# A change to a kernel

A Trainium2 kernel in raw Bass. Each change is traced through the code before it is run; then its result is given, and at the end why.

## The inputs

From the reference program:

~~~python
D_MODEL = 1024
BATCH = 1
SEQ = 256
DEPTH = 2
D_MIX = 2 * D_MODEL
SSD_WIDTH = D_MIX // 2
SSD_HEAD_DIM = 64
SSD_HEADS = SSD_WIDTH // SSD_HEAD_DIM
SSD_GROUPS = 2
SSD_STATE = 64
SSD_CONV = 4
SSD_CHUNK = 128
D_XBC = SSD_WIDTH + 2 * SSD_GROUPS * SSD_STATE
D_SSD_IN = SSD_WIDTH + D_XBC + SSD_HEADS
MLSTM_WIDTH = D_MIX // 4
MLSTM_HEAD_DIM = 128
MLSTM_HEADS = MLSTM_WIDTH // MLSTM_HEAD_DIM
MLSTM_CONV = 4
MLSTM_CHUNK = 128
D_MLSTM_IN = 2 * MLSTM_WIDTH + 2 * MLSTM_HEADS
RWKV_WIDTH = D_MIX // 4
RWKV_HEAD_DIM = 64
RWKV_HEADS = RWKV_WIDTH // RWKV_HEAD_DIM
RWKV_DECAY_RANK = 64
RWKV_AAA_RANK = 64
RWKV_GATE_RANK = 128
D_RWKV_IN = 3 * RWKV_WIDTH + RWKV_DECAY_RANK + RWKV_AAA_RANK + RWKV_GATE_RANK
D_IN = D_SSD_IN + D_MLSTM_IN + D_RWKV_IN
D_FF = 2816
FFN_HALF = 0.5
EPS = 1e-6
RWKV_GN_EPS = 64e-5
_first_inputs = first_inputs
_narrow_inputs = first_inputs
CTX_LEN = 256
GRID_W = 64
N_MIXERS = 2
FFN_DIM = 2816
N_FOURIER_GROUPS = 4
RET_HEADS = 4
N_MOD = 9
def setup_inputs(seed=0):
    out = dict(first_inputs(seed))
    for name, value in second_inputs(seed + 1).items():
        if name != "x":
            out[name + "_2"] = value
    return out
def setup_inputs(seed=0):
    import zlib
    import numpy as np
    out = dict(_drawn_inputs(seed))
    spreads = {}
    factors = {'ctx_2': 7.327,
     'c_ctx_2': 6.366,
     'ada_b_2': 8.0,
     'norm_g_2': 8.0,
     'final_g_2': 7.871,
     'four_b_2': 64.0,
     'ret_decay_2': 7.111}
    for name, (base, spread) in spreads.items():
        noise = np.random.default_rng([zlib.crc32(name.encode()), seed]).standard_normal(out[name].shape)
        drawn = base * np.exp(spread * noise) if base else spread * noise
        out[name] = jnp.asarray(drawn.astype(out[name].dtype))
    for name, factor in factors.items():
        out[name] = (out[name] * factor).astype(out[name].dtype)
    return out
~~~

## The kernel

This version passes the check below. Parts that the changes do not touch are left out, as marked.

~~~python
from contextlib import ExitStack
import numpy as np
import concourse.bass as bass
from concourse import mybir
F32 = mybir.dt.float32
F32R = mybir.dt.float32r
ALU = mybir.AluOpType
ACT = mybir.ActivationFunctionType
AX = mybir.AxisListType.X
P = 128
DECAY = float(np.exp(-0.5))
COLS1 = [("n1", 8), ("nm", 8), ("n2", 8), ("cw", 56), ("cb", 14), ("sn", 8), ("mn", 4), ("mu", 14),
# ... lines 13 to 17 left out
ROWS = 27648
END = 229248
LINE = 128
# ... lines 21 to 23 left out
        self.sem, self.n, self.at, self.counting = sem, 0, {}, True
# ... lines 25 to 50 left out
        self.eng, self.chained, self.seen, self.before = eng or Counting(), chained, {}, None
# ... lines 52 to 63 left out
        self.before = part.line.sem, part.line.n
# ... lines 65 to 83 left out
class Map:
    def __init__(self, nc, at, over=""):
        self.nc, self.at, self.name = nc, at, over
# ... lines 87 to 93 left out
    def split(self, name, *shape):
        return self.take(name + "_h", *shape, dt=F32R), self.take(name + "_l", *shape, dt=F32R)
class Core:
    def __init__(self, nc, A, ctx):
        self.nc, self.A, self.ctx = nc, A, ctx
        self.lines, self.stages, self.order, self.opening = {}, {}, [], {}
        m = Map(nc, (nc.sbuf_base + LINE - 1) // LINE * LINE)
        at = [m.at + 8192 * i for i in range(5)] + [END - 8192 * (2 + i) for i in range(RAW - 5)]
        m.at = at[4] + 8192
# ... lines 103 to 118 left out
        m.at = (m.at + LINE) // 256 * 256 + LINE
        self.free, self.end = m.at + LINE // 2, END
# ... lines 121 to 142 left out
    def at(self, offset, name, *shape):
        return Map(self.nc, self.free + offset).take(name, *shape)
    def split(self, offset, name, *shape):
        return Map(self.nc, self.free + offset).split(name, *shape)
# ... lines 147 to 149 left out
        at = l * NCOL1
# ... lines 151 to 229 left out
        before = self.hislot[w][1]
# ... lines 231 to 240 left out
        for src, width, s, _, i, _, before in self.tiles:
# ... lines 242 to 252 left out
    def run(self, name, e, split=None):
        going = {}
        for pos, which in enumerate(self.order):
# ... lines 256 to 258 left out
            for w in self.early[pos] if split else ():
                split(e, w)
            next(going[which], None)
            for w in self.late[pos] if split else ():
                split(e, w)
class Stage:
    phases, his, places, since, tail, spare, his_first, near, hold = 1, 0, 0, (), 1, None, 0, 5, {}
    def __init__(self, K, kind, who, after=()):
        self.K, self.after, self.tiles, self.mine, self.last_of = K, after, {}, [], {}
# ... lines 268 to 290 left out
        K, A = self.K, self.K.A
# ... lines 292 to 301 left out
        K, A = self.K, self.K.A
# ... lines 303 to 334 left out
        K = self.K
# ... lines 336 to 352 left out
    def __init__(self, K, who, before, rows, hs, xs, o, scale, bias=None, mod=None, turn=None):
        super().__init__(K, "norm", who)
        self.before, self.rows, self.hs, self.scale, self.bias, self.mod = before, rows, hs, scale, bias, mod
# ... lines 356 to 363 left out
        at = 2 * (j % 4) if len(self.rows) == 2 else 2 + 2 * (j % 3)
# ... lines 365 to 372 left out
        K = self.K
# ... lines 374 to 451 left out
        K, at = self.K, 8 * (3 * j + 1)
# ... lines 453 to 474 left out
        K = self.K
# ... lines 476 to 490 left out
        K = self.K
# ... lines 492 to 511 left out
class Gated:
    def __init__(self, gates, rows, rot):
        self.gates, self.rows, self.rot = gates, rows, rot
    def vector(self, v, s, k, t, h, bank):
        c = slice(h * 512, (h + 1) * 512)
        o = self.rot[:, h, :]
# ... lines 518 to 536 left out
class Ffn(Stage):
    def __init__(self, K, who, norm, finish, gu, down, parts, nt, rot, hf):
# ... lines 539 to 541 left out
        self.rot, self.hf, self.tail, self.loads = rot, hf, nt, ()
# ... lines 543 to 565 left out
        at = 4 * (k % 2) + 2 * (j % 2)
# ... lines 567 to 573 left out
    def tensor(self, p):
        K, nt, N, hs, hf = self.K, self.nt, 128 * self.nt, self.norm.hs, self.hf
        self.enter(p)
        n, J = 0, 0
        for k, count in enumerate(self.parts):
# ... lines 579 to 598 left out
            for group in self.groups[k]:
# ... lines 600 to 605 left out
                for at, ((i, chunk), t) in enumerate(order):
# ... lines 607 to 612 left out
                    for h in range(2):
                        c = slice(h * 512, (h + 1) * 512)
                        x = mm3(p, self.back(k, t, h)[:, :], hf[0][:, j, rows], hf[1][:, j, rows], wh[:, c], wl[:, c],
# ... lines 616 to 627 left out
    def scalar(self, a):
        N = 128 * self.nt
# ... lines 630 to 633 left out
        for k, count in enumerate(self.parts):
            for j in range(count):
                s = self.rot[:, J % 3, :]
# ... lines 637 to 644 left out
                a().activation(self.hf[0][:, j, 0:N], s, ACT.Copy).then_inc(*a.mark(self.ac, "hi", J))
# ... lines 646 to 654 left out
    def vector(self, v):
        N = 128 * self.nt
        self.enter(v)
        J = 0
        for k, count in enumerate(self.parts):
            for j in range(count):
                s = self.rot[:, J % 3, :]
# ... lines 662 to 665 left out
                v().tensor_tensor(self.hf[1][:, j, 0:N], s, self.hf[0][:, j, 0:N].bitcast(F32),
# ... lines 667 to 678 left out
class RowNorm(Stage):
    phases = 2
    def __init__(self, K, who, before, gain, junk, src, result=None, ctx=None):
        super().__init__(K, "rows", who)
        self.before, self.gain, self.junk, self.src, self.result, self.ctx = before, gain, junk, src, result, ctx
# ... lines 684 to 693 left out
        K = self.K
# ... lines 695 to 709 left out
        K = self.K
# ... lines 711 to 730 left out
class Mixer:
    def __init__(self, K, l):
# ... lines 733 to 738 left out
        self.hx = m.split(who + "hx", 8, 256)
        self.gl = m.take(who + "gl", 256)
        assert m.at == K.free + ROWS
# ... lines 742 to 746 left out
        self.ys = out.split("ys", 16, 256)
# ... lines 748 to 780 left out
        xt, zt = (Map(K.nc, first + i).split(who + f"ys{i}", 4, 256) for i in (0, 8192))
# ... lines 782 to 810 left out
        A, l, small = self.K.A, self.l, self.M.small
# ... lines 812 to 816 left out
        K = self.K
# ... lines 818 to 829 left out
        K, us = self.K, self.M.us
# ... lines 831 to 853 left out
        K, M, ps = self.K, self.M, self.K.ps
        t1, A, D = M.t[1], self.ac, self.dv
# ... lines 856 to 906 left out
        K, M, l, ps = self.K, self.M, self.l, self.K.ps
# ... lines 908 to 943 left out
        K, M, l, ps = self.K, self.M, self.l, self.K.ps
# ... lines 945 to 1008 left out
        K, M, ps = self.K, self.M, self.K.ps
        E, D, A, G = self.pe, self.dv, self.ac, self.po
# ... lines 1011 to 1089 left out
        K, M, ps = self.K, self.M, self.K.ps
# ... lines 1091 to 1114 left out
        K, M, ps, D = self.K, self.M, self.K.ps, self.dv
# ... lines 1116 to 1164 left out
        K, M, G = self.K, self.M, self.po
# ... lines 1166 to 1196 left out
        K, M, ps, E, D = self.K, self.M, self.K.ps, self.pe, self.dv
# ... lines 1198 to 1281 left out
        K, M, l, ps, E, D = self.K, self.M, self.l, self.K.ps, self.pe, self.dv
# ... lines 1283 to 1339 left out
        K, M, E, hx = self.K, self.M, self.pe, self.M.hx
# ... lines 1341 to 1390 left out
        K, M, E = self.K, self.M, self.rest.pe
# ... lines 1392 to 1429 left out
        K, M, D = self.K, self.M, self.dv
# ... lines 1431 to 1452 left out
        v().tensor_scalar(M.nA, M.nA, -1.0, None, ALU.mult).then_inc(*v.mark(D, "A"))
# ... lines 1454 to 1488 left out
        K, M, ps, E, D, A = self.K, self.M, self.K.ps, self.pe, self.dv, self.ac
# ... lines 1490 to 1570 left out
        K, M, ps, E, D, A = self.K, self.M, self.K.ps, self.pe, self.dv, self.ac
# ... lines 1572 to 1610 left out
        K, M, ps, E, D, A = self.K, self.M, self.K.ps, self.pe, self.dv, self.ac
# ... lines 1612 to 1659 left out
        K, M, T, g, q = self.K, self.M, n // 4, n // 2 % 2, n % 2
# ... lines 1661 to 1679 left out
        K, M = self.K, self.M
# ... lines 1681 to 1714 left out
        K, M, ps, E, D, A = self.K, self.M, self.K.ps, self.pe, self.dv, self.ac
# ... lines 1716 to 1801 left out
        K, M, ps, E, D, A = self.K, self.M, self.K.ps, self.pe, self.dv, self.ac
# ... lines 1803 to 1866 left out
        K, M, ps, E, D, A = self.K, self.M, self.K.ps, self.pe, self.dv, self.ac
# ... lines 1868 to 1966 left out
        K = self.K
# ... lines 1968 to 2022 left out
        K, ys = self.K, self.ys
# ... lines 2024 to 2076 left out
class Fourier(Stage):
    his, phases, places, tail = 2, 15, 7, 4
    def __init__(self, K, who, before, l, rows, finish):
        super().__init__(K, "four", who)
        self.before, self.l, self.rows, self.finish = before, l, rows, finish
        self.Z, self.fs = K.at(0, "fZ", 2, 4, 257), K.split(16384, "fs", 8, 512)
        self.wx, self.d2, self.mid = K.at(67584, "fwx", 1024), K.at(63488, "fd2", 2, 512), K.at(71680, "fmid", 256)
        self.wxs = [Map(K.nc, K.free + at).take(f"fwx{at}", 1024, dt=F32R) for at in (12288, 67584)]
        self.hT, self.rot, self.d1 = K.at(72704, "fhT", 8, 256), K.at(80896, "frot", 2, 512), K.at(84992, "fd1", 2, 257)
        self.sines, self.fx = K.at(87104, "fsin", 2, 256), K.split(98304, "fx", 512)
# ... lines 2087 to 2101 left out
        K, E = self.K, self.pe
# ... lines 2103 to 2159 left out
    def scalar(self, a):
        K, E, A, l = self.K, self.pe, self.ac, self.l
# ... lines 2162 to 2165 left out
        for s in range(2):
            for i in range(21):
# ... lines 2168 to 2180 left out
                elif i >= 16:
# ... lines 2182 to 2188 left out
                    if g:
                        a.wait_ge(*self.dv["e", n - 1])
                        a().activation(self.fs[0][:, 2 * g - 2:2 * g, half(s)], self.rot[:, (g - 1) % 2, :].rearrange(
# ... lines 2192 to 2219 left out
    def vector(self, v):
        K, E, D, l = self.K, self.pe, self.dv, self.l
# ... lines 2222 to 2226 left out
        for s in range(2):
            for i in range(21):
                n = 21 * s + i
                if self.mine_dve(n):
# ... lines 2231 to 2237 left out
                    elif i < 20:
                        g = i - 16
                        u, sines, o = self.bank(n)[:, 0:256], self.sines[:, g % 2, :], self.rot[:, g % 2, :]
# ... lines 2241 to 2271 left out
    def low(self, v, s, g):
        fs = (ALL, slice(2 * g, 2 * g + 2), half(s))
        v.wait_ge(*self.ac["hi", s, g])
        v().tensor_tensor(self.fs[1][fs], self.rot[:, g % 2, :].rearrange("p (a b) -> p a b", a=2),
# ... lines 2276 to 2317 left out
        K, hs = self.K, self.norm.hs
# ... lines 2319 to 2335 left out
        K, hs, D, A, n = self.K, self.norm.hs, self.dv, self.ac, 6 * h + first + kh
# ... lines 2337 to 2350 left out
        K, ps, E, D, A = self.K, self.K.ps, self.pe, self.dv, self.ac
# ... lines 2352 to 2394 left out
        K, ps, E, D, A, C = self.K, self.K.ps, self.pe, self.dv, self.ac, self.K.A
# ... lines 2396 to 2436 left out
        K, ps, E, D, A = self.K, self.K.ps, self.pe, self.dv, self.ac
# ... lines 2438 to 2462 left out
                                  ALU.mult).then_inc(*v.mark(D, "w", h, q))
            yield
            for t in range(2):
                v.wait_ge(*E["y", h, t])
                v().tensor_copy(y[:, t, :], ps[5 + t][:, :]).then_inc(*v.mark(D, "y", h, t))
            v().tensor_reduce(self.mu, y, AX, ALU.add).then_inc(*v.mark(D, "sum", h))
            v().tensor_scalar(self.mu, self.mu, 1.0 / 512, None, ALU.mult).then_inc(*v.mark(D, "mu", h))
            for t in range(2):
                v().tensor_scalar(y[:, t, :], y[:, t, :], self.mu[:, t:t + 1], None,
                                  ALU.subtract).then_inc(*v.mark(D, "yc", h, t))
            yield
            v.wait_ge(*self.po["r", h])
            for t in range(2):
                v.wait_ge(*A["g", h, t])
                v().scalar_tensor_tensor(out=y[:, t, :], in0=y[:, t, :], scalar=self.va[:, t:t + 1], in1=self.g[:, t, :],
                                         op0=ALU.mult, op1=ALU.mult).then_inc(*v.mark(D, "yn", h, t))
            yield
            yield
    def gpsimd(self, g):
        va = self.va
        self.enter(g)
        yield
        yield
        for h in range(4):
            for _ in range(4):
                yield
            g.wait_ge(*self.ac["sq", h, 1])
            g().tensor_scalar(va, va, 1.0 / 512, 1e-6, ALU.mult, ALU.add).then_inc(*g.mark(self.po, "ms", h))
            g().tensor_tensor(va, va, self.K.st[:, 500:501].broadcast_to([P, 2]), ALU.pow).then_inc(*g.mark(self.po, "r", h))
            yield
            yield
def network(K):
    A, order, stages = K.A, K.order, K.stages
    filled, rows_of = [0], []
    def put(name, stage):
        stages[name], stage.key = stage, name
        return stage
    def run(s):
        order.append(s.key)
    def fill(n=1):
        for _ in range(n):
            if filled[0] < Ada.phases:
                filled[0] += 1
                run(K.ada)
    def fill_to(tiles):
        while filled[0] < min(4 * tiles, Ada.phases):
            fill()
    def ffn(s, gates=(), late=0):
        gates = list(gates)
        for k, count in enumerate(s.parts):
            for j in range(count):
                run(s)
                if s.nt == 4:
                    fill(4)
                elif filled[0] or j > 3:
                    fill()
                if gates and j >= late:
                    run(gates.pop(0))
            for g in s.groups[k]:
                if len(g) == 1:
                    for _ in range(s.nt if g == s.groups[k][-1] else 1):
                        run(s)
                    if s.nt == 2:
                        fill(2)
    def join(s, *norms):
        norm = norms[-1]
        for t in range(s.tail):
            run(s)
            if len(norms) > 1:
                if t:
                    run(norm)
                run(norms[0])
            elif s.tail < 4 or t:
                run(norm)
        if s.tail == 4 or len(norms) > 1:
            run(norm)
        run(norm)
    def first(l, which, before, since=()):
        name, gain = f"f{which}{l}", "n1" if which == 1 else "n2"
        norm = put(name + "n", Norm(K, name + "n", [before], K.xa, K.split(8192, name + "hs", 8, 256),
# ... lines 2543 to 2549 stand in the diff
            for _ in range(3):
                run(norm)
            run(setup)
        else:
            join(before, norm)
        if (l, which) != (1, 2):
            ffn(s)
        return s
    def mixers(l, before):
        M = Mixer(K, l)
        norm = put(f"mn{l}", Norm(K, f"mn{l}", [before], K.xa, M.hx, K.at(ROWS, f"mn{l}xs", 2, 1024),
                                  K.at(ROWS + 8192, f"mn{l}no", 3, 512), lambda c, s: K.col(l, "nm", c)))
        norm.idle = 0, 14
        prw = put(f"prw{l}", ProjRw(K, l, M, norm))
        prep = put(f"prep{l}", Prep(K, l, M, prw))
        inv = put(f"inv{l}", Inv(K, l, M, prep))
        scan = put(f"scan{l}", Scan(K, l, M, inv))
        rest = put(f"rest{l}", Rest(K, l, M, norm, prep))
        ev = put(f"rout{l}", RestOut(K, l, M, rest, inv))
        ssd = put(f"ssd{l}", Ssd(K, l, M, scan, ev))
        ml = put(f"ml{l}", Mlstm(K, l, M, scan, ev, ssd))
        out = put(f"out{l}", MixOut(K, f"out{l}", M, rest, scan, ssd, ml, A["w_out"][l], Whole(K.xa)))
        def beside(s, *counts):
            for n in counts:
                run(s)
                for i in range(n):
                    run(rest)
        def conv(n=1):
            for _ in range(n):
                run(ev)
        join(before, norm)
        for _ in range(prw.phases):
            run(prw)
        for i in range(4):
            run(rest)
        beside(prep, 0, 4, 6, 6, 2, 4, 2, 0)
        beside(inv, 1, 1)
        conv()
        beside(inv, 1, 1)
        conv()
        beside(inv, 1, 2)
        conv()
        beside(inv, 1, 2)
        conv()
        beside(inv, 1, 1)
        conv()
        beside(inv, 1, 1)
        conv()
        beside(inv, 1, 2)
        conv()
        beside(inv, 2, 1)
        conv()
        beside(inv, 1, 1)
        for i in range(2):
            beside(inv, 1)
            conv()
            beside(inv, 1)
        beside(inv, 1, 1, 1)
        conv()
        beside(inv, 2, 2)
        conv()
        beside(inv, 3)
        beside(scan, 4)
        conv()
        beside(scan, 4)
        conv(2)
        beside(scan, 6)
        conv(7)
        beside(scan, 3, 3, 4, 4)
        conv()
        for i in range(10):
            run(rest)
        beside(scan, 10)
        conv(2)
        for s in "osmsmsmsmsmsmsmsmsmsmsmsmsmsmsmsmomomomomoo":
            run({"s": ssd, "m": ml, "o": out}[s])
        return out, [ssd, ml]
    def half_ffn(l, j, nt, parts, rows, before, xs, o, hs, gb, rot, fin, hf, spare, turn=None):
        name, N = f"half{l}{j}", 128 * nt
        gb = K.at(gb, name + "gb", nt // 2, 1024)
        hs = [Map(K.nc, K.free + at).take(f"{name}hs{i}", 8, N, dt=F32R) for i, at in enumerate(hs)]
        hf = [Map(K.nc, K.free + at - LINE // 2).take(f"{name}hf{i}", max(parts), N, dt=F32R) for i, at in enumerate(hf)]
        norm = put(name + "n", Norm(K, name + "n", [before], rows[:nt], hs, K.at(xs, name + "xs", nt, 1024),
                                    K.at(o, name + "no", 3, 512), lambda c, v: K.sct[:, c, v:v + 1],
                                    lambda c, v: K.mods[:, l, 24 * j + c, v:v + 1], (l, j), turn))
        if j == 0:
            rows_of.append(put(f"grow{l}", GateRows(K, l, norm, 6)))
        gates = put(name + "g", Gates(K, name + "g", [norm], rows_of[l], j, nt // 2, gb))
        s = put(name, Ffn(K, name, norm, Gated(gates, rows, K.at(fin, name + "fin", 2, 512)), A["ffn_gu_2"][l, j // 2],
                          A["ffn_w_down_2"][l, j // 2], parts, nt, K.at(rot, name + "rot", 3, N), hf))
        if spare:
            s.spare = Map(K.nc, K.free + spare).take(name + "hi", 2048, dt=F32R)
        return norm, [rows_of[l]] * (0 if j else 2) + [gates], s
    setup = put("set", Setup(K))
    K.setup, K.ada = setup, put("ada", Ada(K, setup))
    run(setup)
    K.opening = {0: 3, 1: 4}
    ct = Map(K.nc, K.end - 8192).take("ct", 2, 1024)
    both = K.xa + [ct[:, t, :] for t in range(2)]
    s = setup
# ... lines 2650 to 2656 stand in the diff
                                 (ROWS, 50176), 16384, [2, 3, 0, 1])
    norm.idle = 0, 30
    ffn(s, [norm, norm], late=8)
    fill_to(36)
    join(s, rows1, norm)
    ffn(half, gates)
    gb, rot = K.at(49152, "four_gb", 2, 1024), K.at(59392, "four_fin", 2, 512)
    gates = put("fourgates", Gates(K, "fourg", [half], rows_of[0], 1, 2, gb))
    four = put("four", Fourier(K, "four", half, 0, both, Gated(gates, both, rot)))
    for s in (half, half, four, half, half, four, gates, four, four, four, four, four, four):
        run(s)
    for _ in range(3):
        run(four)
    norm, gates, half = half_ffn(0, 2, 4, [11, 11], both, four, 0, 16384, (45056, 61440), 90112, 77824, 83968, (0, 22528),
                                 90112)
    norm.idle = 0, 17
    join(four, norm)
    ffn(half, gates)
    fill_to(72)
    before = half
    norm, gates, half = half_ffn(1, 0, 4, [11, 11], both, before, 45056, 61440, (0, 16384), 90112, 32768, 38912,
                                 (45056, 67584), 69632)
    norm.idle = 0, 22
    join(before, norm)
    ffn(half, gates)
    yT, hs = K.at(8192, "retyT", 16, 256), K.split(24576, "reths", 8, 512)
    m = Map(K.nc, K.free + 57344)
    norm = put("retn", Norm(K, "retn", [half], both, hs, K.at(8192, "retxs", 4, 1024), K.at(57344, "retno", 3, 512),
                            lambda c, v: K.sct[:, c, v:v + 1], lambda c, v: K.mods[:, 1, 24 + c, v:v + 1], (1, 1)))
    ret = put("ret", Ret(K, "ret", norm, yT, ct, m))
    ret.spare = K.area().take("rethi", 2048, dt=F32R)
    assert m.at <= K.end - 2 * 8192, (m.at, K.end - 2 * 8192)
    ys = K.split(24576, "ys", 16, 256)
    gb, rot = K.at(57344, "retgb", 1, 1024), K.at(63488, "retfin", 2, 512)
    gates = put("retgates", Gates(K, "retg", [ret], rows_of[1], 1, 1, gb))
    rout = put("retout", Out(K, "retout", [ret], A["ret_w_out_2"][0], yT, ys, Gated(gates, K.xa, rot), 6))
    norm.idle = 0, 22
    join(half, norm)
    for _ in range(ret.phases):
        run(ret)
    for q in range(rout.phases - rout.tail):
        run(rout)
        if q < 1:
            run(gates)
    norm, gates, half = half_ffn(1, 2, 2, [22], K.xa, rout, 8192, 16384, (53248, 61440), 69632, 79872, 75776, (8192, 30720),
                                 None)
    half.since = [ret]
    norm.idle = 0, 21
    join(rout, norm)
    ffn(half, gates)
    K.final = put("rows2", RowNorm(K, "rows2", [half], K.at(83968, "fg", 1024), K.at(53248, "junk2", 2, 1024), A["final_g_2"],
                                   K.out))
    half.loads = [K.final]
    for _ in range(half.tail):
        run(half)
        run(K.final)
def build(nc, A, out):
    with ExitStack() as ctx:
        K = Core(nc, A, ctx)
        K.out = out
        network(K)
        K.plan()
        for name in ("pe", "ac", "dv", "po"):
            program(K, name, None)
        K.start_over()
        block = ctx.enter_context(nc.Block())
        @block.sync
        def _(eng):
            sp = Engine(eng, False)
            K.setup.sync(sp)
            K.fetch(sp)
            K.final.store(sp)
        @block.tensor
        def _(eng):
            program(K, "pe", eng)
        @block.scalar
        def _(eng):
            program(K, "ac", eng)
        @block.vector
        def _(eng):
# ... lines 2737 to 2775 left out
def layout(x):
# ... lines 2777 to 2809 left out
    for n in ("x", "mlstm_wq", "mlstm_wk", "mlstm_wv", "rwkv_w_up", "rwkv_a_up", "rwkv_g_up", "w_out", "ctx_2",
              "final_norm", "final_g_2", "ret_w_out_2"):
# ... lines 2812 to 2840 left out
    arrays, A = {}, {}
# ... lines 2842 to 2844 left out
        A[name] = nc.dram_tensor("in_" + name, a.shape, mybir.dt.from_np(a.dtype), kind="ExternalInput").ap()
# ... lines 2846 to 2849 left out
~~~

## The check

Each version is built for the chip and then run in the instruction-level simulator with its race detector on. The run must end, and the outputs must be finite and agree with the reference within bounds. A version can fail by a data race, a semaphore race, a deadlock, NaN or inf, wrong values, a read of memory that it has not written, or a refusal by the build. The simulator fills memory that was never written with NaN and refuses most reads of bytes that still belong to an earlier tile. The race detector takes semaphore waits and drains, with what follows from them, as order. Queue order serves between TensorE's matmuls and transposes, except in the row-tile case below; on another engine it does not order a compute instruction's write after an earlier compute instruction's read, whatever the distance. It also counts as data races, when nothing orders them, two engines on one PSUM bank and 32-partition quadrant, reads included; two matmuls from different row tiles of one tiling mode into one bank and quadrant; and two Pool instructions in which different Q7 cores both read or both write the same 16 partitions, the cores being counted from each operand's start partition. A wait on an engine's compute instruction covers its earlier compute instructions. Most reads of SBUF or PSUM bytes last written under another tensor's name are refused, padding included.

## Change 1, to the kernel above

~~~diff
--- before.py
+++ after.py
@@ -2543,7 +2543,7 @@
                                     K.at(ROWS, name + "xs", 2, 1024), K.at(ROWS + 8192, name + "no", 3, 512),
                                     lambda c, s: K.col(l, gain, c)))
         s = put(name, Ffn(K, name, norm, Half(K.xa), A[f"ffn{which}_w_gate_up"][l], A[f"ffn{which}_w_down"][l], [22], 2,
-                          K.at(8192 + 16384, name + "rot", 3, 256), K.split(ROWS + 16384 + LINE // 2, name + "hf", 22, 256)))
+                          K.at(8192 + 16384, name + "rot", 3, 256), K.split(ROWS + 16384 - LINE // 2, name + "hf", 22, 256)))
         s.since = since
         norm.idle = None if before is setup else (0, 15) if which == 1 else (4, 15)
         if before is setup:
@@ -2650,7 +2650,7 @@
     for l in range(2):
         s = first(l, 1, s)
         s = first(l, 2, *mixers(l, s))
-    rows1 = put("rows1", RowNorm(K, "rows1", [s], K.at(89088 + LINE // 2, "fn", 1024), K.at(ROWS, "junk1", 2, 1024), A["final_norm"],
+    rows1 = put("rows1", RowNorm(K, "rows1", [s], K.at(89088, "fn", 1024), K.at(ROWS, "junk1", 2, 1024), A["final_norm"],
                                  None, ct))
     s.loads = [rows1]
     norm, gates, half = half_ffn(0, 0, 4, [11, 11], both, rows1, ROWS, ROWS + 16384, (0, 72704), 16384, 93184, 89088,
~~~

### Trace

1. Hunk one, in `first`: `hf` moves from `ROWS + 16384 + LINE // 2` to `ROWS + 16384 - LINE // 2`, 128 bytes lower, for all four f-stages (f10, f20, f11, f21). It touches the `hf` pair `_h`/`_l`, shape [P, 22, 256], F32R. Hunk two: `fn`, the gain row of rows1, moves from `89088 + LINE // 2` to 89088, 64 bytes lower. No semaphore, PSUM bank, shape or loop count changes.

2. Byte ranges, as offsets from `K.free`. ROWS + 16384 = 44032. Each half of `hf` is 22 × 256 × 4 = 22528 bytes.
   - Before: `_h` 44096..66624, `_l` 66624..89152.
   - After: `_h` 43968..66496, `_l` 66496..89024.
   - `fn` is 4096 bytes: before 89152..93248, after 89088..93184.

3. Does `fn`, loaded while f21 runs (`s.loads = [rows1]`), meet `hf_l`? `hf_l` now ends at 89024 and `fn` begins at 89088, so 64 bytes lie between them.

4. Does `fn` meet a buffer of half00? From `half_ffn(0, 0, 4, ...)` with `hs` at (0, 72704), the second `hs` is 72704 + 16384 = 89088, ending where `fn` begins. `fin` at 89088..93184 now coincides with `fn`; it overlapped most of it before. `fin` is used in the gated output of half00, and half00 follows rows1 through its norm. `rot` at 93184 no longer touches `fn`, so that move loosens the layout.

5. Are the new addresses legal? `self.free` is 128 + 64 = 192 modulo 256. `hf` lands at 128 modulo 256, the phase that `half_ffn` gives its own `hf` with `- LINE // 2`. `fn` lands at 192, like most other `K.at` tensors. Both are multiples of four bytes, which is the element start rule in the Trainium skill's page "SBUF — State Buffer". The rounding inside `take` is left out.

6. Which buffers of the f-stage itself lie below 43968? `hs` is 8192..24576, `rot` 24576..27648, `xs` 27648..35840, and `no` 35840..41984 (3 × 512 × 4 = 6144). None reaches the new start.

7. Which other tensors are live beside `hf`? For f21, `ffn(s, [norm, norm], late=8)` runs two phases of half00's norm inside the loop over j, at j = 8 and j = 9. That norm has `xs=ROWS`, nt = 4: 4 × 4096 = 16384 bytes, 27648..44032. Slot 0 is 27648..31744, slot 1 ends at 35840, slot 2 at 39936, and slot 3 is 39936..44032. Before, `hf_h` began at 44096, clear by 64 bytes. Now bytes 43968..44032 belong to both slot 3 and `hf_h`.

8. Is slot 3 written that early? `turn` is `[2, 3, 0, 1]` and rows 2 and 3 are `ct`, ready without f21. Rows 0 and 1 wait for rows1. `junk1` occupies 27648..35840, exactly slots 0 and 1, which fits slots 2 and 3 being filled first. The early phases cannot be writing `hs`: 0..16384 overlaps f21's own `hs` at 8192, which gate-up still reads. So the early work goes to `xs`, including slot 3 at about j = 9. The norm's body is left out, so the slot index is an inference from these lines.

9. What is lost? The shared 64 bytes are the first 16 floats of `hf_h[:, 0, :]`. They are written at J = 0 by `activation(self.hf[0][:, j, 0:N], s, ACT.Copy)`. `parts` is [22], so the down products reading `hf[0][:, j, rows]` come after all 22 trips. With j = 0 and t = 0, `rows` is 0..128 and covers those columns. The bytes by then were last written under half00's `xs` name, and TensorE reads them as `hf`.

10. Would a race be reported earlier? The vector engine reads `hf_h[:, 0]` at J = 0, and `rot` slots rotate by three, so by j = 8 that read lies several handshakes back. The down matmuls come after all 22 gate-up trips on TensorE. These orders make a stale-name read likelier than an unordered pair, but the norm's writing engine and its waits are left out, so a race stays possible.

11. Other f-stages: f10, f20 and f11 run no norm beside their loop, and the following norms of their kind begin in `join`; nothing printed places a live tensor at 43968..44096 there.

12. Forecast: `fn` is harmless. The moved `hf` overlaps the last 64 bytes of half00's `xs`, filled while f21 still needs `hf_h[:, 0]`. The down matmul should be refused on bytes holding another tensor's data; a data race is the alternative.

Verdict before the run: it reads memory that it has not written, or goes out of bounds (chance of passing: 8 in 100).

### Result

The version read memory that it had not written, or went out of bounds.

~~~text
RuntimeError: Attempt to read data for sbuf tensor f21hf_h_235 (id: 192) accessed memory that's potentially conflicting with
  - half00xs_244 (line 88, 
~~~

## Trying a fix

Steps 7 to 9 found this: the read of `f21hf_h_235` meets `half00xs_244` in bytes 43968..44032; the message is cut after "(line 88, ". `hf` must start no lower than 44032 and end by `fn` at 89088. Its 45056 bytes fit exactly, so both tensors stay lowered.

~~~diff
--- before.py
+++ after.py
@@ -2544,5 +2544,5 @@
                                     lambda c, s: K.col(l, gain, c)))
         s = put(name, Ffn(K, name, norm, Half(K.xa), A[f"ffn{which}_w_gate_up"][l], A[f"ffn{which}_w_down"][l], [22], 2,
-                          K.at(8192 + 16384, name + "rot", 3, 256), K.split(ROWS + 16384 - LINE // 2, name + "hf", 22, 256)))
+                          K.at(8192 + 16384, name + "rot", 3, 256), K.split(ROWS + 16384, name + "hf", 22, 256)))
         s.since = since
         norm.idle = None if before is setup else (0, 15) if which == 1 else (4, 15)
~~~

`hf` now fills 44032..89088, between the end of `xs` slot 3 and the start of `fn`, with no byte shared. It lies at 192 modulo 256, as `K.split(8192, name + "hs", 8, 256)` does, so the phase should be legal. The remaining risks are rounding inside `take`, which would break the exact fit, and a fault of the lowered `fn` beyond the first refusal. Both look small. Chance of passing: 90 in 100.

The patched version passed the check.

The run confirms that the build accepts `hf` at 44032..89088 and that the exact fit holds. The patched version was not run on a chip. The patch cures the fault, since the shared bytes are gone, and adds no order. It gives up 64 of the 128 bytes of lowering and the phase of 128 modulo 256. "must ... end by `fn` at 89088" holds only while `fn` stays there.

## Why change 1 failed

Two buffers may share no byte that both need at the same time. Here the rule comes from the code's offsets together with the message. Before the change, `+ LINE // 2` kept 64 bytes free between the norm's `xs` and `hf`. The reading instruction is likely a down matmul; the message does not say. A chip would be harmed (not run): the down product would multiply `xs` floats as hidden values.

The trace in hindsight. The forecast was right, by the right cause. Steps 7 to 9 decided it, and they hold.

Step 8 inferred the early write of slot 3 from `turn` and `junk1`, with the norm's body left out. Steps 9 and 10 rest partly on left-out lines for `rows` and for the handshakes. The result settles that `xs` data stood there when `hf_h` was read, and that no data race was reported first.

The pass of the patched version, which keeps `fn` at 89088, bears out that the lowered `fn` is harmless.

To carry over. When a hand-placed SBUF buffer is moved by even half a line, add up the end of every neighbour in bytes, including buffers of a later stage whose norm is started inside the current stage's loop.
